# A change to a kernel

A Trainium2 kernel in Tile for eight cores. Each change is traced through the code before it is run; then its result is given, and at the end why.

## The reference

~~~python
import jax, jax.numpy as jnp
from jax import lax
import numpy as np
D_MODEL = 1024
BATCH = 1
SEQ = 1024
DEPTH = 1
SB_HEADS = 8
SB_HEAD_DIM = 64
SB_WIDTH = SB_HEADS * SB_HEAD_DIM
SB_BLOCK = 128
GLA_HEADS = 4
GLA_DK = 64
GLA_DV = 128
GLA_KW = GLA_HEADS * GLA_DK
GLA_VW = GLA_HEADS * GLA_DV
GLA_RANK = 16
GLA_TAU = 16.0
GLA_CHUNK = 64
D_FF = 2816
CONV_WIDTH = 3
EPS = 1e-6
IN_SIZES = (SB_WIDTH, SB_WIDTH, SB_WIDTH,
            GLA_KW, GLA_KW, GLA_VW, GLA_VW,
            GLA_RANK,
            D_MODEL, D_MODEL)
IN_TOTAL = sum(IN_SIZES)
kernel_name = "hybrid_stickbreak_gla_convffn"
def rms_norm(x, g):
    xf = x.astype(jnp.float32)
    xf = xf * lax.rsqrt(jnp.mean(xf * xf, axis=-1, keepdims=True) + EPS)
    return xf.astype(x.dtype) * g
def to_heads(t, n_heads):
    b, s, _ = t.shape
    return t.reshape(b, s, n_heads, -1).transpose(0, 2, 1, 3)
def from_heads(t):
    b, h, s, d = t.shape
    return t.transpose(0, 2, 1, 3).reshape(b, s, h * d)
def stick_breaking_attention(q, k, v):
    s_len, dh = q.shape[2], q.shape[3]
    scale = dh ** -0.5
    outs = []
    for i0 in range(0, s_len, SB_BLOCK):
        end = i0 + SB_BLOCK
        qb = q[:, :, i0:end]
        kb = k[:, :, :end]
        vb = v[:, :, :end]
        z = jnp.einsum('bhqd,bhkd->bhqk', qb, kb).astype(jnp.float32) * scale
        t_idx = i0 + jnp.arange(SB_BLOCK)[:, None]
        s_idx = jnp.arange(end)[None, :]
        strict = s_idx < t_idx
        log_keep = jnp.where(strict, jax.nn.log_sigmoid(-z), 0.0)
        tail = lax.cumsum(log_keep, axis=3, reverse=True) - log_keep
        log_w = jax.nn.log_sigmoid(z) + tail
        w = jnp.where(strict, jnp.exp(log_w), 0.0)
        outs.append(jnp.einsum('bhqk,bhkd->bhqd', w.astype(v.dtype), vb))
    return jnp.concatenate(outs, axis=2)
def gla_chunked(q, k, v, log_a):
    b, h, s_len, dk = q.shape
    dv = v.shape[-1]
    c = GLA_CHUNK
    n = s_len // c
    qf = q.astype(jnp.float32).reshape(b, h, n, c, dk)
    kf = k.astype(jnp.float32).reshape(b, h, n, c, dk)
    vf = v.astype(jnp.float32).reshape(b, h, n, c, dv)
    cum = jnp.cumsum(log_a.reshape(b, h, n, c, dk), axis=3)
    cum_last = cum[:, :, :, -1:]
    q_dec = qf * jnp.exp(cum)
    k_inv = kf * jnp.exp(-cum)
    k_to_end = kf * jnp.exp(cum_last - cum)
    att = jnp.einsum('bhnck,bhnsk->bhncs', q_dec, k_inv)
    causal = jnp.tril(jnp.ones((c, c), dtype=bool))
    att = jnp.where(causal, att, 0.0)
    o_intra = jnp.einsum('bhncs,bhnsv->bhncv', att, vf)
    d_state = jnp.einsum('bhnck,bhncv->bhnkv', k_to_end, vf)
    chunk_decay = jnp.exp(cum_last[:, :, :, 0])
    def step(state, inp):
        dec, ds = inp
        return dec[..., None] * state + ds, state
    init = jnp.zeros((b, h, dk, dv), jnp.float32)
    _, states_before = lax.scan(step, init,
                                (jnp.moveaxis(chunk_decay, 2, 0), jnp.moveaxis(d_state, 2, 0)))
    states_before = jnp.moveaxis(states_before, 0, 2)
    o_inter = jnp.einsum('bhnck,bhnkv->bhncv', q_dec, states_before)
    return (o_intra + o_inter).reshape(b, h, s_len, dv)
def mixing_sublayer(xn, w_in, b_gate, w_alpha_up, b_alpha, gla_norm_g,
                    w_branch_sb, w_branch_gla, w_out):
    proj = xn @ w_in
    offsets = np.cumsum(IN_SIZES)[:-1].tolist()
    (sb_q, sb_k, sb_v, g_q, g_k, g_v, g_r, g_a,
     gate_sb, gate_gla) = jnp.split(proj, offsets, axis=-1)
    o_sb = stick_breaking_attention(to_heads(sb_q, SB_HEADS),
                                    to_heads(sb_k, SB_HEADS),
                                    to_heads(sb_v, SB_HEADS))
    o_sb = from_heads(o_sb)
    a_pre = (g_a @ w_alpha_up + b_alpha).astype(jnp.float32)
    log_a = jax.nn.log_sigmoid(a_pre) / GLA_TAU
    o_gla = gla_chunked(to_heads(g_q, GLA_HEADS) * (GLA_DK ** -0.5),
                        to_heads(g_k, GLA_HEADS),
                        to_heads(g_v, GLA_HEADS),
                        to_heads(log_a, GLA_HEADS))
    o_gla = o_gla * lax.rsqrt(jnp.mean(o_gla * o_gla, axis=-1, keepdims=True) + EPS)
    o_gla = from_heads(o_gla).astype(xn.dtype) * gla_norm_g * jax.nn.silu(g_r)
    y = (jax.nn.sigmoid(gate_sb + b_gate[0]) * (o_sb @ w_branch_sb)
         + jax.nn.sigmoid(gate_gla + b_gate[1]) * (o_gla @ w_branch_gla))
    return y @ w_out
def causal_depthwise_conv(u, w, bias):
    k_w = w.shape[0]
    s_len = u.shape[1]
    up = jnp.pad(u, ((0, 0), (k_w - 1, 0), (0, 0)))
    out = bias
    for i in range(k_w):
        out = out + up[:, i:i + s_len] * w[i]
    return out
def conv_ffn(hn, w_ffn_in, conv_w, conv_b, w_ffn_out):
    u = hn @ w_ffn_in
    a, g = jnp.split(u, 2, axis=-1)
    a = causal_depthwise_conv(a, conv_w, conv_b)
    return (jax.nn.gelu(a) * g) @ w_ffn_out
def setup_float32(seed: int = 0) -> dict:
    key = jax.random.key(0)
    ks = jax.random.split(key, 16)
    f32 = jnp.float32
    def nrm(k, shape, scale):
        return jax.random.normal(k, shape, f32) * scale
    return {
        "x": jax.random.normal(ks[0], (BATCH, SEQ, D_MODEL), f32),
        "norm_mix_g": 1.0 + nrm(ks[1], (DEPTH, D_MODEL), 0.02),
        "w_in": nrm(ks[2], (DEPTH, D_MODEL, IN_TOTAL), D_MODEL ** -0.5),
        "b_gate": nrm(ks[3], (DEPTH, 2, D_MODEL), 0.02),
        "w_alpha_up": nrm(ks[4], (DEPTH, GLA_RANK, GLA_KW), GLA_RANK ** -0.5),
        "b_alpha": nrm(ks[5], (DEPTH, GLA_KW), 0.1),
        "gla_norm_g": 1.0 + nrm(ks[6], (DEPTH, GLA_VW), 0.02),
        "w_branch_sb": nrm(ks[7], (DEPTH, SB_WIDTH, D_MODEL), SB_WIDTH ** -0.5),
        "w_branch_gla": nrm(ks[8], (DEPTH, GLA_VW, D_MODEL), GLA_VW ** -0.5),
        "w_out": nrm(ks[9], (DEPTH, D_MODEL, D_MODEL), D_MODEL ** -0.5),
        "norm_ffn_g": 1.0 + nrm(ks[10], (DEPTH, D_MODEL), 0.02),
        "w_ffn_in": nrm(ks[11], (DEPTH, D_MODEL, 2 * D_FF), D_MODEL ** -0.5),
        "conv_w": nrm(ks[12], (DEPTH, CONV_WIDTH, D_FF), CONV_WIDTH ** -0.5),
        "conv_b": nrm(ks[13], (DEPTH, D_FF), 0.01),
        "w_ffn_out": nrm(ks[14], (DEPTH, D_FF, D_MODEL), D_FF ** -0.5),
        "norm_final_g": 1.0 + nrm(ks[15], (D_MODEL,), 0.02),
    }
def reference_float32(x, norm_mix_g, w_in, b_gate, w_alpha_up, b_alpha, gla_norm_g,
              w_branch_sb, w_branch_gla, w_out, norm_ffn_g, w_ffn_in, conv_w,
              conv_b, w_ffn_out, norm_final_g):
    h = x
    for i in range(DEPTH):
        xn = rms_norm(h, norm_mix_g[i])
        h = h + mixing_sublayer(xn, w_in[i], b_gate[i], w_alpha_up[i], b_alpha[i],
                                gla_norm_g[i], w_branch_sb[i], w_branch_gla[i], w_out[i])
        hn = rms_norm(h, norm_ffn_g[i])
        h = h + conv_ffn(hn, w_ffn_in[i], conv_w[i], conv_b[i], w_ffn_out[i])
    return rms_norm(h, norm_final_g)
_drawn_inputs = setup_float32
def setup_float32(seed=0):
    import zlib
    import numpy as np
    out = dict(_drawn_inputs(seed))
    spreads = {}
    factors = {'norm_mix_g': 3.195,
     'b_gate': 8.0,
     'b_alpha': 3.611,
     'gla_norm_g': 8.0,
     'norm_ffn_g': 11.425,
     'conv_b': 31.669,
     'norm_final_g': 8.188}
    for name, (base, spread) in spreads.items():
        noise = np.random.default_rng([zlib.crc32(name.encode()), seed]).standard_normal(out[name].shape)
        drawn = base * np.exp(spread * noise) if base else spread * noise
        out[name] = __import__('jax').numpy.asarray(drawn.astype(out[name].dtype))
    for name, factor in factors.items():
        out[name] = (out[name] * factor).astype(out[name].dtype)
    return out
def setup_inputs():
    return {k: jnp.asarray(v).astype(jnp.bfloat16) for k, v in setup_float32(0).items()}
def reference(**inputs):
    out = reference_float32(**{k: v.astype(jnp.float32) for k, v in inputs.items()})
    return jax.tree.map(lambda v: v.astype(jnp.bfloat16), out)
~~~

## The kernel

This version passes the check below. Parts that the changes do not touch are left out, as marked.

~~~python
import numpy as np
import ml_dtypes
from concourse import bass, mybir
from concourse.libnrt import PhysicalAddress, get_dma_mask_from_physical, logical_to_physical_core_id
BF = mybir.dt.bfloat16
F16 = mybir.dt.float16
F32 = mybir.dt.float32
I32 = mybir.dt.int32
U16 = mybir.dt.uint16
ACTF = mybir.ActivationFunctionType
ALU = mybir.AluOpType
PSUM = bass.MemoryType.PSUM
P = 128
D = 1024
H = 512
EPS = 1e-6
CORES8 = ("core_a", "core_b", "hbm")
GROUPS = [list(range(8))]
FF = 352
JW = (128, 128, 96)
NEG = -30000.0
def input_shard_spec():
    return {
        "w_alpha_up": (None, None, ("core_a", "core_b")),
        "b_alpha": (None, ("core_a", "core_b")),
        "conv_w": (None, None, CORES8),
        "conv_b": (None, CORES8),
        "gla_norm_g": (None, CORES8),
    }
def _consts():
    s = np.arange(P)[:, None]
    t = np.arange(P)[None, :]
    t6 = np.arange(64)[None, :]
    same = (s // 64) == (t // 64)
    bf = np.concatenate(
# ... lines 36 to 54 left out
def kernel(tc, ins, outs):
    nc = tc.nc
    pe, act, dve, pool, sp = nc.tensor, nc.scalar, nc.vector, nc.gpsimd, nc.sync
    out = outs[0]
    w_in = ins["w_in"]
    bf_np, f16_np, f32_np = _consts()
    cbf_d = nc.inline_tensor(bf_np, name="cbf")
    cf16_d = nc.inline_tensor(f16_np, name="cf16")
    cf32_d = nc.inline_tensor(f32_np, name="cf32")
    def dep(i2, i1, sync):
        kind = mybir.DependencyClass.Sync if sync else mybir.DependencyClass.NoSync
        tc.add_manual_dep(
            i2.ins, i1.ins.name,
            mybir.DependencyInfo(kind, mybir.DependencyReason.DATA),
            reason="order",
        )
    with (
        tc.tile_pool(name="const", bufs=1) as cp,
        tc.tile_pool(name="wts", bufs=1) as wp,
        tc.tile_pool(name="acts", bufs=1) as ap,
        tc.tile_pool(name="work", bufs=1) as kp,
        tc.tile_pool(name="ps", bufs=6, space=PSUM) as pp,
        tc.tile_pool(name="psacc", bufs=1, space=PSUM) as pacc,
    ):
        def bank(dt=F32):
            return pp.tile([P, 512 if dt == F32 else 1024], dt, name="bank", tag="bank")
        def accb():
            return [pacc.tile([P, H], F32, name=f"acc{i}", tag=f"acc{i}") for i in range(2)]
        xnT = [ap.tile([P, 8, 8, 64], BF, name=f"xnT{h}") for h in range(2)]
        rxS = [ap.tile([64, 8, 64], BF, name=f"rxS{h}") for h in range(2)]
        rxG = ap.tile([P, 8, 2, 64], BF, name="rxG")
        gate = [ap.tile([P, 8, 2, 64], F16, name=f"gate{h}") for h in range(2)]
        hnT = xnT
        mR = [[ap.tile([P, 8, 64], BF, name=f"mR{h}{j}") for j in range(3)] for h in range(2)]
        gat = [t[:].rearrange("p r k t -> p r (k t)") for t in xnT]
        shared = [t[:] for t in (*xnT, *rxS, rxG, *gate, *mR[0], *mR[1])]
        NSEM = 19
        col_cm = tc.collective(replica_groups=GROUPS, shared_outs=shared, sems=NSEM)
        cc = col_cm.__enter__()
        E = mybir.EngineType
        man = tc.manual_schedule(engines={E.PE, E.Activation, E.DVE, E.Pool, E.SP})
        man.__enter__()
        sem_i = [0]
        def bcast(dst, src, full, **kw):
            s = cc.sems[sem_i[0]]
            sem_i[0] += 1
            inc = cc.remote_dma_broadcast_einops(dst, src, remote_sem=s, **kw)
            trig = cc.last_trigger
            cc.wait_inc(s, inc, acquire=[full])
            return trig
        x_t = [ap.tile([P, H], BF, name=f"x_t{h}") for h in range(2)]
        pid = sp.partition_id()
        c64 = sp.snap(pid * 64)
        for h in range(2):
            sp.dma_start(out=x_t[h][:], in_=ins["x"][0, bass.ds(c64 + h * 512, 64), :].rearrange("t (c f) -> c t f", c=2))
        def load_g(eng, src, nm):
            t = cp.tile([P, H], BF, name=nm)
            for ch in range(2):
                eng.dma_start(out=t[ch * 64:ch * 64 + 64, :], in_=src[:, ch * H:ch * H + H].to_broadcast([64, H]))
            return t
        pairm = cp.tile([P, P], F32, name="pairm")
        act.dma_start(out=pairm[:], in_=cf32_d[:, :])
        gmix = load_g(act, ins["norm_mix_g"][0:1, :], "gmix")
        cbf = cp.tile([P, 2 * P + 128], BF, name="cbf_s")
        act.dma_start(out=cbf[:], in_=cbf_d[:, :])
# ... lines 120 to 123 left out
        mhalf = cp.tile([P, 1], F32, name="mhalf")
        pool.memset(mhalf[:], -0.5)
        warm = cp.tile([P, 1], F32, name="warm")
        act.activation(warm[:], mhalf[:], ACTF.Softplus)
        w_a = wp.tile([P, 8, 320], BF, name="w_a", tag="w_a")
        w_sqk = wp.tile([P, 8, 128], BF, name="w_sqk")
        w_ga = wp.tile([P, 8, 16], BF, name="w_ga")
        w_gc = wp.tile([P, 8, 256], BF, name="w_gc")
        w_r = wp.tile([P, 8, 64], BF, name="w_r")
        def wcols(c, n):
            return w_in[0, :, bass.ds(c, n)].rearrange("(k p) c -> p k c", p=P)
        h64 = sp.snap((pid // 2) * 64)
        c128 = sp.snap(pid * 128)
        f352 = sp.snap(pid * FF)
        w_al = cp.tile([16, 64], BF, name="w_al")
        b_al = cp.tile([1, 64], BF, name="b_al")
        sp.dma_start(out=w_ga[:], in_=wcols(3072, 16))
        sp.dma_start(out=w_al[:], in_=ins["w_alpha_up"][0, :, :])
        sp.dma_start(out=b_al[:], in_=ins["b_alpha"][0:1, :])
        sp.dma_start(out=w_sqk[:, :, 0:64], in_=wcols(c64, 64))
        sp.dma_start(out=w_sqk[:, :, 64:128], in_=wcols(c64 + 512, 64))
        sp.dma_start(out=w_a[:, :, 64:128], in_=wcols(c64 + 1024, 64))
        sp.dma_start(out=w_a[:, :, 128:192], in_=wcols(c64 + 2048, 64))
        scr = [wp.tile([P, 8 * D], BF, name=f"scr{i}", tag=f"fo{i + 1}") for i in range(2)]
        scr_at = [0, 0]
        def carve(i, shape, dt):
            size = 4 if dt == F32 else 2
            n = 1
            for v in shape[1:]:
# ... lines 153 to 159 left out
            if len(shape) == 3:
                v = v.rearrange("p (a b) -> p a b", b=shape[2])
            return v
        epsb = cp.tile([P, 1], F32, name="epsb")
        pool.memset(epsb[:], EPS / 2)
        par_rows = [slice(0, 64), slice(64, 128)]
        G = slice(64, 128)
        def norm_steps(src, g, dst, cp_eng=None):
            junk = kp.tile([P, H], BF, name="junk")
            ss = kp.tile([P, 1], F32, name="ss", bufs=2)
            act.activation(junk[:], src, ACTF.Square, accum_out=ss[:])
            yield
            pm = bank()
            pe.matmul(pm[:, 0:1], pairm[:], ss[:], start=True, stop=True)
            a = kp.tile([P, 1], F32, name="ra", bufs=2)
            dve.tensor_scalar(a[:], pm[:, 0:1], 1.0 / D, EPS, ALU.mult, ALU.add)
            r = kp.tile([P, 1], F32, name="rr", bufs=2)
            pool.tensor_tensor(r[:], a[:], mhalf[:, 0:1], ALU.pow)
            yield
            tp = bank(BF)
            s2 = [kp.tile([P, 256], BF, name=f"nrm_s{q}", bufs=2) for q in range(2)]
            for q in range(2):
                cs = slice(q * 256, q * 256 + 256)
                dve.scalar_tensor_tensor(s2[q][:], src[:, cs], r[:], g[:, cs], ALU.mult, ALU.mult)
            for q in range(2):
                for j in range(2):
                    pe.transpose(tp[:, (2 * q + j) * P:(2 * q + j + 1) * P], s2[q][:, j * P:(j + 1) * P], ident)
            yield
            f = cp_eng or dve.tensor_copy
            tv = tp[:, 0:H].rearrange("p (j c t) -> p c j t", j=4, c=2)
            f(dst[:].rearrange("p (c j) t -> p c j t", c=2), tv)
        def run(g):
            for _ in g:
                pass
        xT = [ap.tile([P, 8, 64], BF, name=f"xT{h}") for h in range(2)]
        sq_j = kp.tile([P, H], BF, name="junk")
        x_ss = [kp.tile([P, 1], F32, name="ss", bufs=2) for _ in range(2)]
        x_pm = [bank() for _ in range(2)]
        x_a = [kp.tile([P, 1], F32, name="ra", bufs=2) for _ in range(2)]
        x_r = [kp.tile([P, 1], F32, name="rr", bufs=2) for _ in range(2)]
        x_s = [[kp.tile([P, 256], BF, name=f"nrm_s{q}", bufs=2) for q in range(2)] for _ in range(2)]
        for h in range(2):
            act.activation(sq_j[:], x_t[h][:], ACTF.Square, accum_out=x_ss[h][:])
            pe.matmul(x_pm[h][:, 0:1], pairm[:], x_ss[h][:], start=True, stop=True)
        def x_rstd(h):
            dve.tensor_scalar(x_a[h][:], x_pm[h][:, 0:1], 1.0 / D, EPS, ALU.mult, ALU.add)
            pool.tensor_tensor(x_r[h][:], x_a[h][:], mhalf[:, 0:1], ALU.pow)
        def x_scale(h):
            for q in range(2):
                cs = slice(q * 256, q * 256 + 256)
                dve.scalar_tensor_tensor(x_s[h][q][:], x_t[h][:, cs], x_r[h][:], gmix[:, cs], ALU.mult, ALU.mult)
        def x_trans(h):
            tp = bank(BF)
            for q in range(2):
                for j in range(2):
                    pe.transpose(tp[:, (2 * q + j) * P:(2 * q + j + 1) * P], x_s[h][q][:, j * P:(j + 1) * P], ident)
            tv = tp[:, 0:H].rearrange("p (j c t) -> p c j t", j=4, c=2)
            dve.tensor_copy(xT[h][:].rearrange("p (c j) t -> p c j t", c=2)[:, :, 0:2, :], tv[:, :, 0:2, :])
            return dve.tensor_copy(xT[h][:].rearrange("p (c j) t -> p c j t", c=2)[:, :, 2:4, :], tv[:, :, 2:4, :])
        x_rstd(0)
        x_scale(0)
        x_rstd(1)
        trig_x = []
        wb = bank()
        def warm_up(n):
            for _ in range(n):
                pe.matmul(wb[:, 0:384], ident, cbf[:], start=True, stop=True)
        gaw = carve(0, [16, 8, P], BF)
        for h in range(2):
            if h:
                x_scale(1)
            xc = x_trans(h)
            if h == 0:
                dep(sp.dma_start(out=w_a[:, :, 192:256], in_=wcols(h64 + 1792, 64)), xc, True)
                gap = bank(BF)
                for k in range(8):
                    pe.transpose(gap[0:16, k * P:(k + 1) * P], w_ga[:, k, :], ident)
                act.copy(gaw.rearrange("p k c -> p (k c)"), gap[0:16, :])
            else:
                alp = bank()
                for k in range(8):
                    pe.matmul(alp[:, k * 64:(k + 1) * 64], gaw[:, k, :], w_al[:], start=True, stop=True)
                act.copy(w_a[:, :, 0:64], alp[:].rearrange("p (k c) -> p k c", k=8))
            warm_up(2 if h == 0 else 5)
            trig_x.append(bcast(xnT[h][:], xT[h][:], xnT[h][:], repeat="R p k t -> S p R k t"))
        bulk = []
        depth = [3]
        def load(out_, in_, after=None):
            d = sp.dma_start(out=out_, in_=in_)
            dep(d, after or (bulk[-depth[0]] if len(bulk) >= 3 else trig_x[1]), True)
            if after is None:
                bulk.append(d)
        load(w_a[:, :, 256:320], wcols(h64 + 1536, 64), trig_x[1])
        cf16 = cp.tile([P, 4 * P], F16, name="cf16_s")
        load(cf16[:], cf16_d[:, :], trig_x[0])
        ntri = cf16[:, 0:P]
        nones = cf16[:, P:2 * P]
        triu = cf16[:, 2 * P:3 * P]
        tris = cf16[:, 3 * P:4 * P]
        bg = cp.tile([P, 2], BF, name="bg")
        load(bg[:], ins["b_gate"][0, :, bass.ds(c128, 128)].rearrange("g p -> p g"), trig_x[0])
        gng = cp.tile([P, 1], BF, name="gng")
        load(gng[64:128, :], ins["gla_norm_g"][0:1, :].rearrange("o p -> p o"), trig_x[0])
        load(w_gc[:, :, 0:128], wcols(c128 + 3088, 128), trig_x[1])
        load(w_gc[:, :, 128:256], wcols(c128 + 4112, 128), trig_x[1])
        load(w_r[:], wcols(c64 + 2560, 64), trig_x[1])
        w_br = wp.tile([P, 2, 4, D], BF, name="w_br")
        w_o = wp.tile([P, 8, D], BF, name="w_o")
        w_f = wp.tile([P, 8, 2 * FF], BF, name="w_f")
        w_fo = [wp.tile([P, 8, D], BF, name="w_fo0")]
        kp_ = lambda src: src.rearrange("(k p) c -> p k c", p=P)
        for br, nm in ((0, "w_branch_sb"), (1, "w_branch_gla")):
            for q in range(4):
                load(w_br[:, br, q:q + 1, :], kp_(ins[nm][0, q * P:(q + 1) * P, :]))
        cwb = cp.tile([P, 3, 4], BF, name="cwb")
        for j, w in enumerate(JW):
            load(cwb[0:w, j, 0:3], ins["conv_w"][0, :, j * P:j * P + w].rearrange("i p -> p i"), bulk[0])
            load(cwb[0:w, j, 3:4], ins["conv_b"][0:1, j * P:j * P + w].rearrange("o p -> p o"), bulk[0])
        gffn = load_g(sp, ins["norm_ffn_g"][0:1, :], "gffn")
        gfin = load_g(sp, ins["norm_final_g"][None, :], "gfin")
        for k in range(8):
            load(w_o[:, k:k + 1, :], kp_(ins["w_out"][0, k * P:(k + 1) * P, :]))
        def load_wf(after):
            n = len(bulk)
            for c0, src0, w in ((0, 0, FF), (FF, 2816 + 320, 32), (FF + 32, 2816, 320)):
                for k in range(0, 8, 4):
                    load(w_f[:, k:k + 4, c0:c0 + w], kp_(ins["w_ffn_in"][0, k * P:(k + 4) * P, bass.ds(f352 + src0, w)]))
                    if len(bulk) == n + 1:
                        dep(bulk[-1], after, True)
        wfo_v = ins["w_ffn_out"][0, :, :].rearrange("(r q) c -> q r c", r=8)
        def load_fo(j, after=None):
            w = JW[j]
            depth[0] = 2
            for r in range(8):
                load(w_fo[j][0:w, r:r + 1, :], wfo_v[j * P:j * P + w, r:r + 1, :])
                if after is not None and r < 2:
                    dep(bulk[-1], after, True)
        qk = ap.tile([P, D], BF, name="qk")
        kq = ap.tile([P, D], BF, name="kq")
        gqp = carve(1, [P, 8, 64], BF)
        scq = cp.tile([P, 1], F32, name="scq")
        pool.memset(scq[0:64, :], 0.125)
        pool.memset(scq[64:128, :], 1.0)
        tok = ap.tile([P, 8, 192], BF, name="tok")
        lsp = carve(1, [P, H], F16)
        sv = lambda i: tok[:, i, 0:64]
        def tok_proj(h):
            for b in range(2):
                pt = bank()
                for i in (2 * b, 2 * b + 1):
                    c = (i % 2) * 256
                    for k in range(8):
                        for e in range(2):
                            pe.matmul(
                                pt[64 * e:64 * e + 64, c:c + 256],
                                xnT[h][:, 2 * i + e, k, :], w_a[:, k, 0:256],
                                start=(k == 0), stop=False, skip_group_check=True,
                            )
                    for e in range(2):
                        pe.matmul(pt[64 * e:64 * e + 64, c:c + 64], onesb[0:1, :], b_al[:], start=False, stop=True, skip_group_check=True)
                i0 = 4 * h + 2 * b
                pv = pt[:].rearrange("p (i c) -> p i c", i=2)
                act.activation(lsp[:, i0 * 64:i0 * 64 + 128].rearrange("p (i c) -> p i c", i=2), pv[:, :, 0:64], ACTF.Softplus, scale=-1.0)
                dve.tensor_copy(tok[:, i0:i0 + 2, :], pv[:, :, 64:256])
                yield
        def qk_proj(h):
            ps = bank()
            for k in range(8):
                pe.matmul(ps[:], w_sqk[:, k, :], xnT[h][:, :, k, :], start=(k == 0), stop=(k == 7))
                if k == 3:
                    yield
            c = slice(h * H, h * H + H)
            act.activation(qk[:, c], ps[:], ACTF.Identity, scale=scq[:])
            dve.tensor_copy(kq[64:128, c], qk[0:64, c])
            dve.tensor_copy(kq[0:64, c], qk[64:128, c])
        gqk = accb()
        def gqk_proj(h):
            for k in range(8):
                pe.matmul(gqk[h][:], w_a[:, k, 192:320], xnT[h][:, :, k, :], start=(k == 0), stop=(k == 7))
                if k == 3:
                    yield
        def g4(r, h, par):
            return gqk[h][r, :].rearrange("p (m e t) -> p m e t", e=2, t=64)[:, :, par, :]
        bgh = cp.tile([P, 2], F32, name="bgh")
        gngh = cp.tile([P, 1], F32, name="gngh")
        gmsg = [ap.tile([P, 8, 2, 64], F16, name=f"gmsg{h}") for h in range(2)]
        def gates_pe(h, br, gp=None, ks=range(8)):
            gp = gp or bank()
            for k in ks:
                pe.matmul(gp[:], w_gc[:, k, br * P:(br + 1) * P], xnT[h][:, :, k, :], start=(k == 0), stop=(k == 7))
            return gp
        def gates_act(h, br, gp):
            act.activation(gmsg[h][:, :, br, :], gp[:].rearrange("p (s t) -> p s t", t=64), ACTF.Tanh, bias=bgh[:, br:br + 1], scale=0.5)
        def gates_send(h):
            return bcast(gate[h][:], gmsg[h][:], gate[h][:], rearrange="R p S g t -> S p R g t")
        def blk(kb, qh):
            return max(kb * P, qh * 512), qh * 512 + 512
        pairs = [(1, 0), (0, 0), (3, 1), (2, 1), (1, 1), (0, 1)]
        spt = {}
        suf = {}
        def zmm(ps, kb, qh):
            lo, hi = blk(kb, qh)
            r = par_rows[kb % 2]
            pe.matmul(ps[:, 0:hi - lo], (qk if kb % 2 else kq)[r, kb * P:kb * P + P], (kq if kb % 2 else qk)[r, lo:hi], start=True, stop=False, skip_group_check=True)
        def zmask(ps, kb, qh, stop):
            if blk(kb, qh)[0] == kb * P:
                pe.matmul(ps[:, 0:P], ident, mneg, start=False, stop=stop, skip_group_check=True)
        def sb_z(m, qh):
            kbs = (2 * m + 1, 2 * m)
            zs = [bank() for _ in kbs]
            for z, kb in zip(zs, kbs):
                zmm(z, kb, qh)
            for z, kb in zip(zs, kbs):
                zmask(z, kb, qh, True)
            for z, kb in zip(zs, kbs):
                lo, hi = blk(kb, qh)
                s = ap.tile([P, hi - lo], F16, name=f"sp{kb}_{qh}")
                spt[kb, qh] = s
                act.activation(s[:, 0:hi - lo], z[:, 0:hi - lo], ACTF.Softplus)
        def sb_suf(m, qh):
            for kb in (2 * m + 1, 2 * m):
# ... lines 381 to 384 left out
                if (kb + 1, qh) in suf:
                    plo, ps_ = suf[kb + 1, qh]
                    t = ap.tile([P, hi - nlo], F16, name=f"suf{kb}_{qh}")
# ... lines 388 to 390 left out
                    suf[kb, qh] = (nlo, t)
                else:
                    suf[kb, qh] = (nlo, s1)
        def r_proj():
            for k in range(8):
                for h in (0, 1):
                    pe.matmul(rp[par_rows[1 - h], :], w_r[:, k, :], xnT[h][:, :, k, :], start=(k == 0), stop=(k == 7), skip_group_check=True)
                if k == 3:
                    yield
            act.activation(r_t[:], rp[:], ACTF.Tanh, scale=0.5)
        run(qk_proj(0))
        run(tok_proj(0))
        sb_z(1, 0)
        sb_z(0, 0)
        run(tok_proj(1))
        sb_suf(1, 0)
        sb_suf(0, 0)
        g = gqk_proj(0)
        next(g)
        sufp = bank()
        pe.matmul(sufp[:], tris, lsp[:], start=True, stop=True)
        cum = bank()
        for i in range(8):
            for par in range(2):
                pe.matmul(cum[par_rows[par], i * 64:(i + 1) * 64], lsp[:, i * 64:(i + 1) * 64], triu[:, par * 64:par * 64 + 64], start=True, stop=True)
        run(g)
        run(gqk_proj(1))
        ep = carve(1, [P, 8, 64], F32)
        em = carve(1, [P, 8, 64], F32)
# ... lines 420 to 427 left out
        dec = ap.tile([P, 8, 2], F32, name="dec")
        for vh in range(2):
            for par in range(2):
                dve.tensor_copy(dec[par_rows[vh], :, par], ep[par_rows[par], :, 63])
        pool.memset(dec[:, 0, 0:1], 0.0)
        dve.tensor_scalar(bgh[:], bg[:], 0.5, None, ALU.mult)
# ... lines 434 to 447 left out
        msgG = ap.tile([P, 8, 2, 64], BF, name="msgG")
        sqf = carve(0, [P, 2, 512], BF)
        sq = sqf.rearrange("p h (s t) -> p h s t", t=64)
        def gla_dec(h):
            for par in range(2):
                act.activation(gqp[par_rows[par], 4 * h:4 * h + 4, :], g4(G, h, par), ACTF.Identity, scale=0.125)
            for par in range(2):
                dve.tensor_tensor(k2[par_rows[par], 4 * h:4 * h + 4, :], g4(par_rows[0], h, par), em[par_rows[par], 4 * h:4 * h + 4, :], ALU.mult)
            pool.tensor_tensor(q2[:, 4 * h:4 * h + 4, :], gqp[:, 4 * h:4 * h + 4, :], ep[:, 4 * h:4 * h + 4, :], ALU.mult)
        def gla_dst():
            ds = [bank() for _ in range(2)]
            for par in range(2):
                r = par_rows[par]
                for i in range(8):
                    for vh in range(2):
                        pe.matmul(ds[par][par_rows[vh], i * 32:i * 32 + 32], kte[r, i * 64:(i + 1) * 64], tok[r, i, 64 + vh * 32:96 + vh * 32], start=True, stop=True, skip_group_check=True)
            return ds
        def gla_scan(ds):
            for par in range(2):
                f = act.copy if par else dve.tensor_copy
                f(vn(dsv)[:, :, :, par], ds[par][:, 0:256].rearrange("p (i v) -> p v i", v=32))
            dve.tensor_tensor_scan(st[:], dcv[:], dsv[:], 0.0, ALU.mult, ALU.add)
        def gla_stb():
            for vh in range(2):
                r = par_rows[vh]
                cs = slice(vh * 32, vh * 32 + 32)
                (act.copy if vh else pool.tensor_copy)(stb[64:128, :, cs], vn(st)[r, :, :, 0].rearrange("p v i -> p i v"))
                dve.tensor_copy(stb[0:64, 1:8, cs], vn(st)[r, :, 0:7, 1].rearrange("p v i -> p i v"))
        def gla_att():
            a = bank()
            for i in range(8):
                for par in range(2):
                    r = par_rows[par]
                    pe.matmul(a[r, i * 64:(i + 1) * 64], k2[r, i, :], q2[r, i, :], start=True, stop=True, skip_group_check=True)
            return a
        def gla_mask(a):
            dve.tensor_tensor(
                attb[:], a[:].rearrange("p (i t) -> p i t", t=64),
                cmask[:, None, :].to_broadcast([P, 8, 64]), ALU.mult,
            )
        def gla_u():
            for h in range(2):
                r = par_rows[1 - h]
                dve.scalar_tensor_tensor(u[G, h, :], r_t[r, :], 1.0, rp[r, :], ALU.add, ALU.mult)
# ... lines 492 to 519 left out
        oT = [ap.tile([P, 2, 4, 64], BF, name=f"oT{h}") for h in range(2)]
        def gla_norm():
            sv_ = rxG[:, :, 1, :].rearrange("p (m e) t -> p m e t", e=2)
            a = kp.tile([P, 4, 64], F32, name="na")
            rg = kp.tile([P, 4, 64], F32, name="nrg")
            dve.tensor_tensor(a[:], sv_[:, :, 0, :], sv_[:, :, 1, :], ALU.add)
            dve.reciprocal(a[:], a[:])
            act.activation(rg[:], a[:], ACTF.Sqrt)
            gv_ = rxG[:, :, 0, :].rearrange("p (m e) t -> p m e t", e=2)
            for h in range(2):
                r = par_rows[h]
                for e in range(2):
                    dve.tensor_tensor(oT[h][par_rows[e], 1, :, :], gv_[r, :, e, :], rg[r, :, :], ALU.mult)
        def branch(h, br):
            y = bank()
            for c in range(8):
                for m in range(4):
                    pe.matmul(y[:, c * 64:(c + 1) * 64], w_br[:, br, m, c * P:(c + 1) * P], oT[h][:, br, m, :], start=(m == 0), stop=(m == 3))
            return y
        y2w = wp.tile([P, 8 * 320], BF, name="y2w", tag="w_a")
        y2 = [y2w[:, h * 1024:(h + 1) * 1024].bitcast(F32).rearrange("p (c t) -> p c t", t=64) for h in range(2)]
        started = {}
        def sb_L(m, qh):
# ... lines 543 to 547 left out
            for L, kb in zip(Ls, kbs):
# ... lines 549 to 555 left out
                w = kp.tile([P, H], BF, name="wexp", bufs=4)
# ... lines 557 to 559 left out
        def sb_av(t, osb):
            m, qh, ws = t
            for w, kb in zip(ws, (2 * m + 1, 2 * m)):
                lo, hi = blk(kb, qh)
                key = (kb % 2, qh)
                pe.matmul(
                    osb[par_rows[kb % 2], lo - qh * H:hi - qh * H], sv(kb), w[:, 0:hi - lo],
                    start=key not in started, stop=(m == 0), skip_group_check=True,
                )
                started[key] = True
        msgS = [ap.tile([64, 8, 64], BF, name=f"msgS{h}") for h in range(2)]
        def sb_msg(h, osb):
            lo = P if h == 0 else 0
            odd = kp.tile([64, H], F32, name="odd")
            act.copy(odd[:, lo:H], osb[64:128, lo:H])
            mv = msgS[h][:].rearrange("p s t -> p (s t)")
            if lo:
                act.copy(mv[:, 0:lo], osb[0:64, 0:lo])
            dve.tensor_tensor(mv[:, lo:H], osb[0:64, lo:H], odd[:, lo:H], ALU.add)
            bcast(rxS[h][:], msgS[h][:], rxS[h][:], rearrange="R p S t -> S p R t")
        hres = [ap.tile([P, H], F32, name=f"hres{h}") for h in range(2)]
        hls = []
        hT = [ap.tile([P, 8, 64], BF, name=f"hT{h}") for h in range(2)]
        def mix_tail(h):
# ... lines 584 to 588 left out
            y1 = kp.tile([P, 8, 64], F32, name="y1")
            yT = kp.tile([P, 8, 64], BF, name="yT")
# ... lines 591 to 593 left out
            for q in range(2):
                cs = slice(4 * q, 4 * q + 4)
                dve.scalar_tensor_tensor(y2[h][:, cs, :], gate[h][:, cs, 1, :], 1.0, ygl[:, q * 256:q * 256 + 256].rearrange("p (c t) -> p c t", t=64), ALU.add, ALU.mult)
                dve.tensor_tensor(yT[:, cs, :], y1[:, cs, :], y2[h][:, cs, :], ALU.add)
            yield
            hp = bank()
            for k in range(8):
                for ch in range(2):
                    pe.matmul(hp[par_rows[ch], :], yT[:, k, :], w_o[:, k, ch * H:ch * H + H], start=(k == 0), stop=(k == 7), skip_group_check=True)
            dve.scalar_tensor_tensor(hres[h][:], hp[:], 0.5, x_t[h][:], ALU.mult, ALU.add)
            hl = ap.tile([P, 2, H], BF, name=f"hl{h}", tag=f"gmsg{h}")
            hls.append(hl)
            g = norm_steps(hres[h][:], gffn, hT[h])
            next(g)
            yield
            next(g)
            pool.tensor_copy(hl[:, 0, :], hres[h][:])
            pool.tensor_tensor(hl[:, 1, :], hres[h][:], hl[:, 0, :], ALU.subtract)
            yield
            run(g)
            trig_h.append(bcast(hnT[h][:], hT[h][:], hnT[h][:], repeat="R p k t -> S p R k t"))
        cw = cp.tile([P, 3, 4], F32, name="cw")
        carry = cp.tile([P, 3, 2], F32, name="carry")
        def ffn_in(h, j):
            w = JW[j]
            pa, pg = bank(), bank()
            def mm(c0, ps, n):
                for k in range(8):
                    pe.matmul(ps[0:n, :], w_f[:, k, c0:c0 + n], hnT[h][:, :, k, :], start=(k == 0), stop=(k == 7))
            mm(j * P, pa, P)
            cv = kp.tile([P, H], F32, name="cv", bufs=2)
            act.activation(cv[0:w, :], pa[0:w, :], ACTF.Identity, bias=cw[0:w, j, 3:4], scale=cw[0:w, j, 2:3])
            w1, w0 = cw[0:w, j, 1:2], cw[0:w, j, 0:1]
            yield
            dve.scalar_tensor_tensor(cv[0:w, 1:H], pa[0:w, 0:H - 1], w1, cv[0:w, 1:H], ALU.mult, ALU.add)
            dve.scalar_tensor_tensor(cv[0:w, 2:H], pa[0:w, 0:H - 2], w0, cv[0:w, 2:H], ALU.mult, ALU.add)
            if h == 0:
                dve.tensor_copy(carry[0:w, j, :], pa[0:w, H - 2:H])
            else:
                dve.scalar_tensor_tensor(cv[0:w, 0:1], carry[0:w, j, 1:2], w1, cv[0:w, 0:1], ALU.mult, ALU.add)
                dve.scalar_tensor_tensor(cv[0:w, 0:2], carry[0:w, j, :], w0, cv[0:w, 0:2], ALU.mult, ALU.add)
            ge = kp.tile([P, H], BF, name="ge", bufs=2)
            act.activation(ge[0:w, :], cv[0:w, :], ACTF.Gelu_apprx_tanh)
            if j < 2:
                mm(FF + 32 + j * P, pg, P)
            else:
                c0 = FF + 32 + 2 * P
                for k in range(8):
                    pe.matmul(pg[par_rows[k % 2], :], w_f[:, k, c0:c0 + 64], hnT[h][:, :, k, :], start=(k < 2), stop=(k > 5), skip_group_check=True)
            yield
            mT = ap.tile([P, 8, 64], BF, name=f"mT{h}{j}", tag=("sp0_0", "sp4_1", "sp3_1", "sp2_1", "sp1_1", "sp0_1")[3 * h + j])
            m2 = mT[:].rearrange("p r t -> p (r t)")
            if j < 2:
                dve.tensor_tensor(m2, pg[:], ge[:], ALU.mult)
            else:
                g2 = kp.tile([64, H], F32, name="odd")
                act.copy(g2[:], pg[64:128, :])
                dve.tensor_tensor(m2[64:96, :], pa[96:128, :], ge[64:96, :], ALU.mult)
                dve.tensor_tensor(g2[:], pg[0:64, :], g2[:], ALU.add)
                dve.tensor_tensor(m2[0:64, :], g2[:], ge[0:64, :], ALU.mult)
            bcast(mR[h][j][0:w, :, :], mT[0:w, :, :], mR[h][j][0:w, :, :], rearrange="R p S t -> S p R t")
        def ffn_out_mm(h, j):
            w = JW[j]
            if j == 0:
                for q in range(2):
                    pe.matmul(po2[h][:], ident, hls[h][:, q, :], start=(q == 0), stop=False, skip_group_check=True)
            for r in range(8):
                for ch in range(2):
                    pe.matmul(
                        po2[h][par_rows[ch], :], mR[h][j][0:w, r, :], w_fo[j][0:w, r, ch * H:ch * H + H],
                        start=False, stop=(j == 2 and r == 7), skip_group_check=True,
                    )
                if r == 3:
                    yield
        epsn = cp.tile([P, 1], F32, name="epsn")
        pool.memset(epsn[:], EPS)
        def final(h):
            junk = kp.tile([P, H], BF, name="junk")
            ss = kp.tile([P, 1], F32, name="ss", bufs=2)
            act.activation(junk[:], po2[h][:], ACTF.Square, accum_out=ss[:])
            yield
            pm = bank()
            pe.matmul(pm[:, 0:1], pairm[:], ss[:], start=True, stop=True)
            a = kp.tile([P, 1], F32, name="ra", bufs=2)
            act.activation(a[:], pm[:, 0:1], ACTF.Sqrt, bias=epsn[:], scale=1.0 / D)
            r2 = kp.tile([P, 1], F32, name="rr", bufs=2)
            dve.reciprocal(r2[:], a[:])
            fo = ap.tile([P, H], BF, name=f"fo{h}", tag=("suf3_1", "suf2_1")[h])
            flat = xnT[h][:].rearrange("p r k t -> p (r k t)")
            gqs = [flat[:, q * 2048:(q + 1) * 2048].rearrange("p (r c) -> p r c", r=8) for q in range(2)]
            css = [slice(q * 256, q * 256 + 256) for q in range(2)]
            sems = cc.sems[sem_i[0]:sem_i[0] + 2]
            sem_i[0] += 2
            for q in range(2):
                dve.scalar_tensor_tensor(fo[:, css[q]], po2[h][:, css[q]], r2[:], gfin[:, css[q]], ALU.mult, ALU.mult)
            for arm in tc.SwitchCoreId([E.Pool], n=128):
                rank = arm.logical % 8
# ... lines 691 to 719 left out
        rp = osB
# ... lines 721 to 760 left out
        for j in (1, 2):
            w_fo.append(wp.tile([P, 8, D], BF, name=f"w_fo{j}", tag=f"fo{j}"))
# ... lines 763 to 791 left out
        po2 = accb()
# ... lines 793 to 800 left out
        sq_warm = kp.tile([P, 1], F32, name="sqw")
# ... lines 802 to 812 left out
~~~

## The check

Each version is built for the chip and then run in the instruction-level simulator with its race detector on. The run must end, and the outputs must be finite and agree with the reference within bounds. A version can fail by a data race, a semaphore race, a deadlock, NaN or inf, wrong values, a read of memory that it has not written, or a refusal by the build. The simulator fills memory that was never written with NaN and refuses most reads of bytes that still belong to an earlier tile. Tile gives a tile its slot at its first write; tiles of one tag take their slots in the order in which the code first writes them, while other ready work may be reordered; a deadlock over slots is found when the kernel is built.

## Change 1, to the kernel above

~~~diff
--- before.py
+++ after.py
@@ -19,6 +19,7 @@
 FF = 352
 JW = (128, 128, 96)
 NEG = -30000.0
+KP = (0, 1, 4, 5, 2, 3, 6, 7)
 def input_shard_spec():
     return {
         "w_alpha_up": (None, None, ("core_a", "core_b")),
@@ -85,10 +86,10 @@
         rxG = ap.tile([P, 8, 2, 64], BF, name="rxG")
         gate = [ap.tile([P, 8, 2, 64], F16, name=f"gate{h}") for h in range(2)]
         hnT = xnT
-        mR = [[ap.tile([P, 8, 64], BF, name=f"mR{h}{j}") for j in range(3)] for h in range(2)]
+        mR = [[ap.tile([P, 6 if j == 2 else 8, 64], BF, name=f"mR{h}{j}") for j in range(3)] for h in range(2)]
         gat = [t[:].rearrange("p r k t -> p r (k t)") for t in xnT]
         shared = [t[:] for t in (*xnT, *rxS, rxG, *gate, *mR[0], *mR[1])]
-        NSEM = 19
+        NSEM = 20
         col_cm = tc.collective(replica_groups=GROUPS, shared_outs=shared, sems=NSEM)
         cc = col_cm.__enter__()
         E = mybir.EngineType
@@ -164,7 +165,12 @@
         pool.memset(epsb[:], EPS / 2)
         par_rows = [slice(0, 64), slice(64, 128)]
         G = slice(64, 128)
-        def norm_steps(src, g, dst, cp_eng=None):
+        def put_T(dst, tp, q):
+            return dve.tensor_copy(
+                dst[:, 4 * q:4 * q + 4, :].rearrange("p (c j) t -> p c j t", c=2),
+                tp[:, q * 256:q * 256 + 256].rearrange("p (j c t) -> p c j t", j=2, c=2),
+            )
+        def norm_steps(src, g, dst):
             junk = kp.tile([P, H], BF, name="junk")
             ss = kp.tile([P, 1], F32, name="ss", bufs=2)
             act.activation(junk[:], src, ACTF.Square, accum_out=ss[:])
@@ -185,9 +191,8 @@
                 for j in range(2):
                     pe.transpose(tp[:, (2 * q + j) * P:(2 * q + j + 1) * P], s2[q][:, j * P:(j + 1) * P], ident)
             yield
-            f = cp_eng or dve.tensor_copy
-            tv = tp[:, 0:H].rearrange("p (j c t) -> p c j t", j=4, c=2)
-            f(dst[:].rearrange("p (c j) t -> p c j t", c=2), tv)
+            for q in range(2):
+                put_T(dst, tp, q)
         def run(g):
             for _ in g:
                 pass
@@ -213,9 +218,7 @@
             for q in range(2):
                 for j in range(2):
                     pe.transpose(tp[:, (2 * q + j) * P:(2 * q + j + 1) * P], x_s[h][q][:, j * P:(j + 1) * P], ident)
-            tv = tp[:, 0:H].rearrange("p (j c t) -> p c j t", j=4, c=2)
-            dve.tensor_copy(xT[h][:].rearrange("p (c j) t -> p c j t", c=2)[:, :, 0:2, :], tv[:, :, 0:2, :])
-            return dve.tensor_copy(xT[h][:].rearrange("p (c j) t -> p c j t", c=2)[:, :, 2:4, :], tv[:, :, 2:4, :])
+            return [put_T(xT[h], tp, q) for q in range(2)]
         x_rstd(0)
         x_scale(0)
         x_rstd(1)
@@ -230,7 +233,7 @@
                 x_scale(1)
             xc = x_trans(h)
             if h == 0:
-                dep(sp.dma_start(out=w_a[:, :, 192:256], in_=wcols(h64 + 1792, 64)), xc, True)
+                dep(sp.dma_start(out=w_a[:, :, 192:256], in_=wcols(h64 + 1792, 64)), xc[1], True)
                 gap = bank(BF)
                 for k in range(8):
                     pe.transpose(gap[0:16, k * P:(k + 1) * P], w_ga[:, k, :], ident)
@@ -241,7 +244,13 @@
                     pe.matmul(alp[:, k * 64:(k + 1) * 64], gaw[:, k, :], w_al[:], start=True, stop=True)
                 act.copy(w_a[:, :, 0:64], alp[:].rearrange("p (k c) -> p k c", k=8))
             warm_up(2 if h == 0 else 5)
-            trig_x.append(bcast(xnT[h][:], xT[h][:], xnT[h][:], repeat="R p k t -> S p R k t"))
+            if h:
+                trig_x.append(bcast(xnT[h][:], xT[h][:], xnT[h][:], repeat="R p k t -> S p R k t"))
+            else:
+                for q in range(2):
+                    d = xnT[0][:, :, 4 * q:4 * q + 4, :]
+                    t_ = bcast(d, xT[0][:, 4 * q:4 * q + 4, :], d, repeat="R p k t -> S p R k t")
+                trig_x.append(t_)
         bulk = []
         depth = [3]
         def load(out_, in_, after=None):
@@ -288,10 +297,12 @@
                         dep(bulk[-1], after, True)
         wfo_v = ins["w_ffn_out"][0, :, :].rearrange("(r q) c -> q r c", r=8)
         def load_fo(j, after=None):
-            w = JW[j]
             depth[0] = 2
             for r in range(8):
-                load(w_fo[j][0:w, r:r + 1, :], wfo_v[j * P:j * P + w, r:r + 1, :])
+                if j < 2:
+                    load(w_fo[j][:, r:r + 1, :], wfo_v[j * P:j * P + P, r:r + 1, :])
+                else:
+                    load(w_fo[2][16 * r:16 * r + 16, 0:6, :], ins["w_ffn_out"][0, r * FF + 2 * P:(r + 1) * FF, :].rearrange("(a p) c -> p a c", p=16))
                 if after is not None and r < 2:
                     dep(bulk[-1], after, True)
         qk = ap.tile([P, D], BF, name="qk")
@@ -306,15 +317,20 @@
         def tok_proj(h):
             for b in range(2):
                 pt = bank()
+                for kh in range(2):
+                    for i in (2 * b, 2 * b + 1):
+                        c = (i % 2) * 256
+                        for k in range(4 * kh, 4 * kh + 4):
+                            for e in range(2):
+                                pe.matmul(
+                                    pt[64 * e:64 * e + 64, c:c + 256],
+                                    xnT[h][:, 2 * i + e, k, :], w_a[:, KP[k], 0:256],
+                                    start=(k == 0), stop=False, skip_group_check=True,
+                                )
+                    if kh == 0:
+                        yield
                 for i in (2 * b, 2 * b + 1):
                     c = (i % 2) * 256
-                    for k in range(8):
-                        for e in range(2):
-                            pe.matmul(
-                                pt[64 * e:64 * e + 64, c:c + 256],
-                                xnT[h][:, 2 * i + e, k, :], w_a[:, k, 0:256],
-                                start=(k == 0), stop=False, skip_group_check=True,
-                            )
                     for e in range(2):
                         pe.matmul(pt[64 * e:64 * e + 64, c:c + 64], onesb[0:1, :], b_al[:], start=False, stop=True, skip_group_check=True)
                 i0 = 4 * h + 2 * b
@@ -325,7 +341,7 @@
         def qk_proj(h):
             ps = bank()
             for k in range(8):
-                pe.matmul(ps[:], w_sqk[:, k, :], xnT[h][:, :, k, :], start=(k == 0), stop=(k == 7))
+                pe.matmul(ps[:], w_sqk[:, KP[k], :], xnT[h][:, :, k, :], start=(k == 0), stop=(k == 7))
                 if k == 3:
                     yield
             c = slice(h * H, h * H + H)
@@ -335,7 +351,7 @@
         gqk = accb()
         def gqk_proj(h):
             for k in range(8):
-                pe.matmul(gqk[h][:], w_a[:, k, 192:320], xnT[h][:, :, k, :], start=(k == 0), stop=(k == 7))
+                pe.matmul(gqk[h][:], w_a[:, KP[k], 192:320], xnT[h][:, :, k, :], start=(k == 0), stop=(k == 7))
                 if k == 3:
                     yield
         def g4(r, h, par):
@@ -346,7 +362,7 @@
         def gates_pe(h, br, gp=None, ks=range(8)):
             gp = gp or bank()
             for k in ks:
-                pe.matmul(gp[:], w_gc[:, k, br * P:(br + 1) * P], xnT[h][:, :, k, :], start=(k == 0), stop=(k == 7))
+                pe.matmul(gp[:], w_gc[:, KP[k], br * P:(br + 1) * P], xnT[h][:, :, k, :], start=(k == 0), stop=(k == 7))
             return gp
         def gates_act(h, br, gp):
             act.activation(gmsg[h][:, :, br, :], gp[:].rearrange("p (s t) -> p s t", t=64), ACTF.Tanh, bias=bgh[:, br:br + 1], scale=0.5)
@@ -394,12 +410,16 @@
         def r_proj():
             for k in range(8):
                 for h in (0, 1):
-                    pe.matmul(rp[par_rows[1 - h], :], w_r[:, k, :], xnT[h][:, :, k, :], start=(k == 0), stop=(k == 7), skip_group_check=True)
+                    pe.matmul(rp[par_rows[1 - h], :], w_r[:, KP[k], :], xnT[h][:, :, k, :], start=(k == 0), stop=(k == 7), skip_group_check=True)
                 if k == 3:
                     yield
             act.activation(r_t[:], rp[:], ACTF.Tanh, scale=0.5)
-        run(qk_proj(0))
-        run(tok_proj(0))
+        g = qk_proj(0)
+        next(g)
+        t0 = tok_proj(0)
+        next(t0)
+        run(g)
+        run(t0)
         sb_z(1, 0)
         sb_z(0, 0)
         run(tok_proj(1))
@@ -619,7 +639,7 @@
             pa, pg = bank(), bank()
             def mm(c0, ps, n):
                 for k in range(8):
-                    pe.matmul(ps[0:n, :], w_f[:, k, c0:c0 + n], hnT[h][:, :, k, :], start=(k == 0), stop=(k == 7))
+                    pe.matmul(ps[0:n, :], w_f[:, KP[k], c0:c0 + n], hnT[h][:, :, k, :], start=(k == 0), stop=(k == 7))
             mm(j * P, pa, P)
             cv = kp.tile([P, H], F32, name="cv", bufs=2)
             act.activation(cv[0:w, :], pa[0:w, :], ACTF.Identity, bias=cw[0:w, j, 3:4], scale=cw[0:w, j, 2:3])
@@ -639,7 +659,7 @@
             else:
                 c0 = FF + 32 + 2 * P
                 for k in range(8):
-                    pe.matmul(pg[par_rows[k % 2], :], w_f[:, k, c0:c0 + 64], hnT[h][:, :, k, :], start=(k < 2), stop=(k > 5), skip_group_check=True)
+                    pe.matmul(pg[par_rows[k % 2], :], w_f[:, KP[k], c0:c0 + 64], hnT[h][:, :, k, :], start=(k < 2), stop=(k > 5), skip_group_check=True)
             yield
             mT = ap.tile([P, 8, 64], BF, name=f"mT{h}{j}", tag=("sp0_0", "sp4_1", "sp3_1", "sp2_1", "sp1_1", "sp0_1")[3 * h + j])
             m2 = mT[:].rearrange("p r t -> p (r t)")
@@ -651,17 +671,20 @@
                 dve.tensor_tensor(m2[64:96, :], pa[96:128, :], ge[64:96, :], ALU.mult)
                 dve.tensor_tensor(g2[:], pg[0:64, :], g2[:], ALU.add)
                 dve.tensor_tensor(m2[0:64, :], g2[:], ge[0:64, :], ALU.mult)
-            bcast(mR[h][j][0:w, :, :], mT[0:w, :, :], mR[h][j][0:w, :, :], rearrange="R p S t -> S p R t")
+            if j < 2:
+                bcast(mR[h][j][:], mT[:], mR[h][j][:], rearrange="R p S t -> S p R t")
+            else:
+                bcast(mR[h][j][:], mT[0:w, :, :], mR[h][j][:], rearrange="R (a p) S t -> S (R p) a t", sizes={"p": 16})
+        NR = (8, 8, 6)
         def ffn_out_mm(h, j):
-            w = JW[j]
             if j == 0:
                 for q in range(2):
                     pe.matmul(po2[h][:], ident, hls[h][:, q, :], start=(q == 0), stop=False, skip_group_check=True)
-            for r in range(8):
+            for r in range(NR[j]):
                 for ch in range(2):
                     pe.matmul(
-                        po2[h][par_rows[ch], :], mR[h][j][0:w, r, :], w_fo[j][0:w, r, ch * H:ch * H + H],
-                        start=False, stop=(j == 2 and r == 7), skip_group_check=True,
+                        po2[h][par_rows[ch], :], mR[h][j][:, r, :], w_fo[j][:, r, ch * H:ch * H + H],
+                        start=False, stop=(j == 2 and r == 5), skip_group_check=True,
                     )
                 if r == 3:
                     yield
~~~

### Trace

**Step 1. The hunks, in order.**
- `KP` is a new tuple of eight indices.
- `mR[h][2]` shrinks to [P, 6, 64]; `NSEM` goes 19 to 20.
- `put_T` replaces the one copy out of `tp` in `norm_steps` and the two in `x_trans`. `cp_eng` goes, and `x_trans` returns a list.
- The `w_a` load depends on `xc[1]`.
- The broadcast of `xT[0]` becomes two, over slots 0–3 and 4–7 of `xnT[0]`.
- `load_fo` for j=2 writes `w_fo[2][16r:16r+16, 0:6, :]`.
- `tok_proj` gains a `kh` loop around `i`, with a yield; its bias matmuls move behind it.
- `qk_proj`, `gqk_proj`, `gates_pe`, `r_proj` and `ffn_in` index weights by `KP[k]`.
- `qk_proj(0)` and `tok_proj(0)` are interleaved at the call.
- The j=2 broadcast folds rows into `(R p)`; `ffn_out_mm` runs `NR[j]` slots over all partitions.

**Step 2. Does `KP` match the new slot order?** A row of `x_t` is (c, t), with columns f of half c, so transposed block J holds feature chunk 4c+J. `put_T` writes slot 4q+2c+j from block J=2q+j.
- q=0: slots 0,1 (c=0) hold chunks 0,1; slots 2,3 (c=1) hold 4,5.
- q=1: slots 4,5 hold 2,3; slots 6,7 hold 6,7.

This is exactly (0,1,4,5,2,3,6,7). Every printed matmul that reads `xnT` or `hnT` takes `KP[k]` for its weight. `w_a[:, :, 0:64]` is filled by `act.copy` from `alp` in natural chunk order, and `tok_proj` reads it as `w_a[:, KP[k], 0:256]`, so the alpha columns agree too. `hT` goes through the same `put_T`. The permutation is right.

**Step 3. Copy operands.** One `put_T` reads `tp[:, 256q:256q+256]` as (j c t) = 2·2·64 and writes four slots of 64: 256 elements each way. DVE reads bf16 in PSUM and writes SBUF, which is legal. Two calls cover all 512 columns and all eight slots, so nothing in `xT` stays unwritten.

**Step 4. Semaphore count.** Printed broadcasts: x now takes 3, gates 2, `rxS` 2, h 2, `mR` 6, and `final` takes 2 per half, 4. That makes 19. The passing total of 19 without the extra x broadcast leaves one for the `rxG` message, whose lines are left out. So 20 are taken, and `NSEM = 20`. Each half has its own semaphore and acquires its own `d`, so no wait can be met by the other half's increments. `trig_x` still has two entries, since `t_` is appended once.

**Step 5. Folded j=2 path: do rows and weights meet?** `mT` row is 16a+p, a=0..5. The destination places rank R at partition 16R+p, slot a. The weight load for r takes rows 352r+256 to 352(r+1), 96 of them, as (a p), to partition 16r+p, slot a. Both mean feature 352R+256+16a+p. Eight ranks fill 128 partitions; slots 0..5 are the only ones `ffn_out_mm` reads, because `NR[2]` is 6. `stop` falls on r=5, and the yield at r=3 is still met. The unwritten slots 6 and 7 of `w_fo[2]` are never read.

**Step 6. Is the folded source a legal DMA pattern?** In `rearrange="R (a p) S t -> S (R p) a t"`, `a` steps 16 partitions in the source. The Trainium skill's DMA page warns that an SBUF-side pattern whose non-leading dim steps whole partitions mis-addresses. Whether the helper cuts this into one transfer per `a` is not in the printed lines. This stays an open doubt, not a finding.

**Step 7. `tok_proj` by hand, h=0, b=0.** `pt = bank()` is [P, 512] F32, 2048 bytes per partition, one PSUM bank. i=0 writes columns 0–255 and i=1 columns 256–511; e picks rows 0–63 (quadrants 0, 1) or 64–127 (quadrants 2, 3).

Before the change, i=0 ran k=0..7 and its bias to the end, and only then did i=1 issue `start=(k == 0)`. The later start could harm nothing, as i=0 added nothing more.

Now:
- kh=0, i=0: k=0 with start, both e; k=1,2,3 accumulate. Columns 0–255 hold the sum of slots 0–3.
- kh=0, i=1: k=0 with start, e=0, then e=1, into columns 256–511 of the same bank and the same quadrants.

Does that second start touch columns 0–255? The Trainium skill's PSUM page says a `first_mm` matmul clears the has_written bits over the whole 2 KiB bank on the quadrants it writes, whatever columns it writes, leaving data in place. So the bits of columns 0–255 are clear after i=1's k=0.
- kh=0, i=1: k=1..3 set and use bits only in columns 256–511.
- kh=1, i=0: k=4, `start=False`, finds clear bits in columns 0–255 and overwrites. The sum of slots 0–3 is gone. k=5,6,7 accumulate on that.
- kh=1, i=1: k=4..7 add correctly.
- The bias for i=0 adds to columns 0–63, whose bits are set by then.

**Step 8. Does anything close it?** TensorE matmuls write in issue order, so the loss is the same on every schedule. The call-level interleave puts `qk_proj` matmuls between, in another bank, which restores no bits. `skip_group_check=True` switches off the group check here. The page also says the chip raises no error for this. b=1 and h=1 repeat the pattern: i=2 loses its half, and so do the corresponding even groups 4 and 6 of `tok`.

**Step 9. What the loss reaches.** For even i, `tok` (the stick-breaking values, the GLA values and the GLA keys for `kte`) and `lsp` come from feature chunks 2, 3, 6, 7 only. These are finite numbers: softplus of a half sum, no unwritten memory. Half of all token pairs carry roughly half the contraction, so both branches are far from the reference.

**Step 10. The remaining groups.** `r_proj` and the j=2 `pg` matmuls open two groups in one bank, but on rows 0–63 and 64–127, which are different quadrants, so their starts do not meet. `qk_proj`, `gqk_proj`, `gates_pe` and `ffn_in`'s `mm` each use one group per bank. The `w_fo[2]` loads keep the chain of two. The bodies of `final` and `mix_tail` are partly left out and are not judged.

**Step 11. Weighing.** The certain fault is in `tok_proj`: i=1's `start=(k == 0)` clears the written bits under i=0's open sum, and k=4 overwrites it. It gives finite wrong values on every schedule. The folded partition pattern in the j=2 broadcast is only possible trouble, unresolved by printed lines. The forecast is a run that ends with outputs outside the bounds.

Verdict before the run: it gives wrong values (chance of passing: 4 in 100).

### Result

The version gave wrong values.

~~~text
AssertionError: relative error 7.165274e-01 > 2e-2
assert 0.7165273537481384 < 0.02
~~~

## Trying a fix

Step 7 found it: the relative error 7.165274e-01 against 2e-2 follows from the second `start=(k == 0)` in `tok_proj`. A repair can clear each bank's bits once, before either open sum. Limiting the start to `i == 2 * b` does so and keeps the `kh` split.

~~~diff
--- before.py
+++ after.py
@@ -326,5 +326,5 @@
                                     pt[64 * e:64 * e + 64, c:c + 256],
                                     xnT[h][:, 2 * i + e, k, :], w_a[:, KP[k], 0:256],
-                                    start=(k == 0), stop=False, skip_group_check=True,
+                                    start=(k == 0 and i == 2 * b), stop=False, skip_group_check=True,
                                 )
                     if kh == 0:
~~~

The first `i` starts with both values of `e`, so the bits of the whole bank are clear in all four quadrants. The second `i` then overwrites columns 256 to 511 at k=0 and adds afterwards, and k=4 adds for both. No count or space changes. The wrong values may have hidden a second fault, most likely in the folded j=2 broadcast of step 6, but that run reached the comparison, so a pass is likely. Chance of passing: 88 in 100.

The patched version passed the check.

The pass confirms that the repeated start caused the wrong values and that no second fault hid behind them in the simulator; the patched version was not run on a chip. The patch cures the fault: each bank and quadrant is started once, by the first matmul issued there. It adds no order and gives up nothing of the change, since the `kh` split and its yield stay. No hunk was tested alone.

## Why change 1 failed

The deciding rule comes from the Trainium skill's PSUM page: a first matmul clears the written bits over the whole 2 KiB bank on the quadrants it writes, and a matmul without a start overwrites where the bit is clear. Before the change, i=0 and its bias finished before i=1 started, which protected these lines. A chip would be harmed likewise: the page records that the overwrite was measured and that no error is raised.

The trace in hindsight. Step 7 decided it, and step 8 rightly found nothing that restores the bits. Step 4's semaphore total leaned on one send in left-out lines. Step 6 left open the folded source `R (a p) S t -> S (R p) a t`. The patch touches only `tok_proj`, and the patched version passes, so in the simulator the fold gives right values. The result settles nothing about the chip for it.

To carry over. When matmul loops are reordered and two accumulation groups share one PSUM bank and quadrant, check that no group's `start=True` is issued while the other still has matmuls to add to a sum already begun, even if their columns are disjoint.
